# A transformer trunk with RWKV, attention, gMLP and feed-forward layers

A Trainium2 kernel in Tile, and a series of changes to it. Each change is traced through the code, then its result is given.

The kernel keeps 512 tokens of 1024 channels in SBUF and forms each large product from three float32r matmuls on high and low parts, most of them made by `split`. In `rwkv_in`, 48 projection steps (three projections, two halves, eight channel blocks) run on TensorE, and `pump` is called twice per step to advance generators held in `queue` and `inv`. `post_k` and `post_r` normalise keys and form head sums, while `inverse` inverts the triangular chunk matrices with PSUM tiles from the two-slot pool `scp`. `rwkv_scan` then walks two groups of eight chunks, advancing the remaining generator in its own `pump`. Instructions are traced in the Python order of the generator steps, and semaphores are derived from the tiles each instruction reads and writes.

## The inputs

The reference program's inputs, by name, type and shape:

~~~text
x: float32 [1, 512, 1024]
mem: float32 [1, 256, 1024]
mem_norm: float32 [1024]
mem_w_kv: float32 [1024, 2048]
ffn1_norm: float32 [2, 1024]
ffn1_w_in: float32 [2, 1024, 5632]
ffn1_w_out: float32 [2, 2816, 1024]
mix_norm: float32 [2, 1024]
xattn_norm: float32 [2, 1024]
xattn_wq: float32 [2, 1024, 1024]
xattn_wo: float32 [2, 1024, 1024]
ffn2_norm: float32 [2, 1024]
ffn2_w_in: float32 [2, 1024, 5632]
ffn2_w_out: float32 [2, 2816, 1024]
rwkv_mu: float32 [1, 6, 1024]
rwkv_w_rkv: float32 [1, 1024, 3072]
rwkv_w0: float32 [1, 1024]
rwkv_w1: float32 [1, 1024, 64]
rwkv_w2: float32 [1, 64, 1024]
rwkv_a0: float32 [1, 1024]
rwkv_a1: float32 [1, 1024, 64]
rwkv_a2: float32 [1, 64, 1024]
rwkv_g1: float32 [1, 1024, 160]
rwkv_g2: float32 [1, 160, 1024]
rwkv_k_k: float32 [1, 1024]
rwkv_k_a: float32 [1, 1024]
rwkv_r_k: float32 [1, 16, 64]
rwkv_ln_w: float32 [1, 1024]
rwkv_ln_b: float32 [1, 1024]
rwkv_w_o: float32 [1, 1024, 1024]
gmlp_w_uv: float32 [1, 1024, 4096]
gmlp_v_norm: float32 [1, 2048]
gmlp_w_s: float32 [1, 16, 128, 128]
gmlp_b_s: float32 [1, 16, 128]
gmlp_w_o: float32 [1, 2048, 1024]
final_norm: float32 [1024]
~~~

## The kernel

This version passes the check below. Parts that the changes do not touch are left out, as marked.

~~~python
import math
from contextlib import ExitStack
import numpy as np
import concourse.bass as bass
import concourse.tile as tile
from concourse import mybir
F32 = mybir.dt.float32
F32R = mybir.dt.float32r
AF = mybir.ActivationFunctionType
ALU = mybir.AluOpType
PSUM = bass.MemoryType.PSUM
DRAM = bass.MemoryType.DRAM
P = 128
C = 1024
T = 512
NT = T // P
KC = C // P
NF = 22
NMEM = 256
N_L1 = KC * 288
HID = 2048
CH = 64
NCH = T // CH
RMS_EPS = 1e-6
GN_EPS = 64e-5
DECAY = math.exp(-0.5)
MU, W0, A0, KK, KA, RK, VN = 0, 6, 7, 8, 9, 10, 11
NCOL = 13
I_ID, I_MA, I_M32, I_IND, I_SEL = 0, 128, 256, 288, 512
NCON = 640
FFN_GROUPS = (range(0, 6), range(6, 14), range(14, 22))
class Trunk:
    def __init__(self, ctx, tc, ins, out, plan):
        self.tc, self.nc, self.ins, self.out = tc, tc.nc, ins, out
        self.ctx = ctx
        self.plan = plan
        self.defer = []
        nc = self.nc
        self.const = ctx.enter_context(tc.tile_pool(name="const", bufs=1))
        self.dram = ctx.enter_context(tc.tile_pool(name="dram", bufs=1, space=DRAM))
        self.small = ctx.enter_context(tc.tile_pool(name="small", bufs=2))
        self.con = self.const.tile([P, NCON], F32, name="con")
        nc.sync.dma_start(self.con, ins["consts"])
        self.cols = self.const.tile([P, NCOL, KC], F32, name="cols")
        nc.sync.dma_start(self.cols, ins["cols"])
        self.mhalf = self.const.tile([P, 32], F32, name="mhalf")
        nc.gpsimd.memset(self.mhalf, -0.5)
        self.ident = self.con[:, I_ID : I_ID + P]
        self.kv_scr = [self.dram.tile([P, 1024], F32, name=f"kv_scr{h}") for h in range(4)]
        self.m_scr = self.dram.tile([2, P, 1024], F32, name="m_scr")
        self.mem_todo = True
        self.x_scr = self.dram.tile([NT, P, C], F32, name="x_scr")
    def pool(self, stack, name, bufs, side=None, space=None):
        kw = dict(name=name, bufs=bufs, reuse_waits="tile")
        if side:
            kw["side"] = side
        if space:
            kw["space"] = space
        return stack.enter_context(self.tc.tile_pool(**kw))
    def open_w(self, stack, raw, split):
        self.wraw = self.pool(stack, "wraw", raw)
        self.wspl = self.pool(stack, "wspl", split)
    def open_main(self, stack):
        self.psp = self.pool(stack, "psp", 8, space=PSUM)
        self.open_w(stack, 3, 5)
        self.xp = self.pool(stack, "xp", 1)
        self.actp = self.pool(stack, "actp", 2)
        self.t2 = self.pool(stack, "t2", 2)
        self.tA = self.pool(stack, "tA", 2)
        self.gp = self.pool(stack, "gp", 1)
    def psum(self):
        return self.psp.tile([P, 512], F32, tag="ps", name="ps")
    def act_tile(self, name):
        hi = self.actp.tile([P, KC, T], F32R, tag="a_hi", name=name + "_hi")
        lo = self.actp.tile([P, KC, T], F32R, tag="a_lo", name=name + "_lo")
        return hi, lo
    def split(self, hi, lo, src, eng=None):
        self.nc.scalar.copy(hi, src)
        for i in range(0, hi.shape[-1], 512) if eng is self.nc.gpsimd else ():
            s = slice(i, i + 512)
            eng.tensor_tensor(lo[:, s], src[:, s], hi[:, s].bitcast(F32), ALU.subtract)
        if eng is not self.nc.gpsimd:
            self.nc.vector.tensor_tensor(lo, src, hi.bitcast(F32), ALU.subtract)
    def wload(self, src, n=1024, eng=None):
        raw = self.wraw.tile([P, n], F32, tag="raw", name="wraw")
        self.nc.sync.dma_start(raw, src)
        hi = self.wspl.tile([P, n], F32R, tag="whi", name="whi")
        lo = self.wspl.tile([P, n], F32R, tag="wlo", name="wlo")
        self.split(hi, lo, raw, eng)
        return hi, lo
    def mm3(self, ps, l, r, start, stop):
        mm = self.nc.tensor.matmul
        mm(ps, l[0], r[0], start=start, stop=False)
        mm(ps, l[0], r[1], start=False, stop=False)
        mm(ps, l[1], r[0], start=False, stop=stop)
    def gemm_a(self, ps, w, act, n0=0, n1=T, nk=KC):
        for k in range(nk):
            self.mm3(
                ps[:, n0:n1],
                [q[:, k * P : (k + 1) * P] for q in w],
                [q[:, k, n0:n1] for q in act],
                k == 0,
                k == nk - 1,
            )
    def gemm_b(self, act, src, nch, evac, nt=NT, nbs=2, stag=0, lead=0, first=None):
        nk = 2 * nch
        for nb in range(nbs):
            ps = [self.psum() for _ in range(nt)]
            st = stag if nb == nbs - 1 else nch if lead and nb == 0 else 0
            def step(t, ch, w):
                for a in range(2):
                    k = 2 * ch + a
                    self.mm3(
                        ps[t],
                        [q[:, k, t * P : (t + 1) * P] for q in act],
                        [q[:, a * 512 : (a + 1) * 512] for q in w],
                        k == 0,
                        k == nk - 1,
                    )
            for ch in range(nch - st):
                w = self.wload(src(nb, ch))
                for t in range(nt):
                    step(t, ch, w)
            ws = [self.wload(src(nb, ch)) for ch in range(nch - st, nch)]
            if first and nb == 0:
                first()
            for t in range(nt):
                for i, w in enumerate(ws):
                    step(t, nch - st + i, w)
                if self.defer and st and (nb or t >= lead - 1 or not lead):
                    self.flush(1)
                evac(t, nb, ps[t])
    def bcast_row(self, pool, row, n, tag):
        t = pool.tile([P, n], F32, tag=tag, name=tag)
        self.nc.scalar.dma_start(t, row.partition_broadcast(P))
        return t
    def sumsq(self, src, n, eps, prev=None):
        nc = self.nc
        for i in range(0, src.shape[-1], 512):
            junk = self.t2.tile([P, 512], F32, tag="t2b", name="junk")
            ss = self.small.tile([P, 1], F32, tag="ss", bufs=4, name="ss")
            nc.scalar.activation(junk, src[:, i : i + 512], AF.Square, accum_out=ss)
            ms = self.small.tile([P, 1], F32, tag="ms", bufs=8, name="ms")
            nc.vector.tensor_scalar(ms, ss, 1.0 / n, eps if prev is None else prev, ALU.mult, ALU.add)
            prev = ms
        return prev
    def rsqrt(self, ms):
        rs = self.small.tile([P, 1], F32, tag="rs", bufs=4, name="rs")
        self.nc.gpsimd.tensor_tensor(rs, ms, self.mhalf[:, 0:1], ALU.pow)
        return rs
    def rstd(self, src, n, eps):
        return self.rsqrt(self.sumsq(src, n, eps))
    def norm_t(self, src, gain, dst, ms=None, xn=None):
# ... lines 154 to 156 left out
        xn = self.tA.tile([P, 1024], F32, tag="xn", name="xn") if xn is None else xn
# ... lines 158 to 160 left out
        def transposes():
            for h in range(2):
                ps = self.psum()
                for j in range(4):
                    k = 4 * h + j
                    nc.tensor.transpose(ps[:, j * P : (j + 1) * P], xn[:, k * P : (k + 1) * P], self.ident)
                dst(h, ps.rearrange("p (k t) -> p k t", k=4))
        return transposes
    def norm_into(self, act, t, src, gain, ms=None):
        def dst(h, ps):
            sl = (slice(None), slice(4 * h, 4 * h + 4), slice(t * P, (t + 1) * P))
            self.split(act[0][sl], act[1][sl], ps)
        return self.norm_t(src, gain, dst, ms)
    def load_x(self, src):
        self.x = self.xp.tile([P, NT, C], F32, tag="x", name="x")
        for t in range(NT):
            self.nc.sync.dma_start(self.x[:, t, :], src[t])
    def begin(self, i):
# ... lines 179 to 185 left out
        if kind == "rwkv":
            self.hT = self.r1.tile([P, KC, T + 1], F32, tag="h", name="hT")
            self.nc.gpsimd.memset(self.hT[:, :, 0:1], 0.0)
            self.pre = self.r1.tile([P, N_L1 + 2 * C], F32, tag="L", name="pre")
# ... lines 190 to 192 left out
    def norm_next(self, i, t, ms=None):
# ... lines 194 to 196 left out
        if kind == "final":
            ms = self.sumsq(src, C, RMS_EPS) if ms is None else self.sumsq(src[:, 512:], C, RMS_EPS, ms)
            rs = self.rsqrt(ms)
            y = self.tA.tile([P, 1024], F32, tag="xn", name="y")
# ... lines 201 to 207 left out
            def dst(h, ps):
                nc.scalar.copy(self.hT[:, 4 * h : 4 * h + 4, 1 + t * P : 1 + (t + 1) * P], ps)
# ... lines 210 to 214 left out
        def evac(t, nb, ps):
            xs = self.x[:, t, nb * 512 : (nb + 1) * 512]
            if scale == 1.0:
                self.nc.vector.tensor_tensor(xs, ps, xs, ALU.add)
            else:
                self.nc.vector.scalar_tensor_tensor(xs, ps, scale, xs, ALU.mult, ALU.add)
            if final and nb == 0:
                if t == 0:
                    self.begin(nxt)
                mss[t] = self.sumsq(xs, C, RMS_EPS)
            if final and nb == 1:
                self.defer.append(self.norm_next(nxt, t, mss[t]))
        mss = {}
        return evac
    def flush(self, n=None):
        for _ in range(len(self.defer) if n is None else n):
            self.defer.pop(0)()
    def ffn(self, l, which, nxt):
# ... lines 233 to 236 left out
        def finish(hT, j, pg, pu):
            s = self.t2.tile([P, T], F32, tag="t2a", name="silu")
            nc.scalar.activation(s, pg, AF.Silu)
            h = self.t2.tile([P, T], F32, tag="t2b", name="h")
            nc.vector.tensor_tensor(h, pu, s, ALU.mult)
            self.split(hT[0][:, j, :], hT[1][:, j, :], h)
# ... lines 243 to 276 left out
    def mem_prep(self):
        nc = self.nc
        self.mem_todo = False
        gain = self.tA.tile([P, C], F32, tag="xn", name="mgain")
        nc.scalar.dma_start(gain, self.ins["mem_norm"].partition_broadcast(P))
        for t in range(2):
            m = self.tA.tile([P, C], F32, tag="m", name="m")
            nc.scalar.dma_start(m, self.ins["mem"][t * P : (t + 1) * P, :])
            def dst(h, ps, t=t):
                o = self.t2.tile([P, 4, P], F32, tag="t2a", name="mo")
                nc.scalar.copy(o, ps)
                d = self.m_scr[h].rearrange("p (k t) -> p k t", k=4)
                nc.scalar.dma_start(d[:, :, t * P : (t + 1) * P], o)
            self.defer.append(self.norm_t(m, gain, dst, xn=m))
    def mem_load(self):
        mT = self.r1.tile([P, 2, KC, NMEM], F32R, tag="h", name="mT")
        for i in range(4):
            raw = self.wraw.tile([P, 512], F32, tag="raw", name="mraw")
            self.nc.sync.dma_start(raw, self.m_scr[i // 2][:, (i % 2) * 512 : (i % 2) * 512 + 512])
            self.split(*[mT[:, j, 2 * i : 2 * i + 2, :].rearrange("p k t -> p (k t)") for j in range(2)], raw)
        self.mT = mT[:, 0], mT[:, 1]
    def mem_k(self):
# ... lines 299 to 301 left out
        for i in range(2 * KC):
# ... lines 303 to 318 left out
            if h == 1:
                o = self.mst.tile([P, NMEM], F32, tag="kst", name="kst")
                nc.scalar.copy(o, ps[:, :NMEM])
                nc.sync.dma_start(self.kv_scr[f // 2][:, (f % 2) * 256 : (f % 2) * 256 + 256], o)
    def mem_v(self):
# ... lines 324 to 326 left out
        for i in range(2 * KC):
# ... lines 328 to 336 left out
            if k == KC - 1:
                for t in range(2):
                    for j in range(2):
                        o = self.mst.tile([P, 256], F32, tag="kst", name="vst")
                        nc.scalar.copy(o, ps[t][:, j * 256 : (j + 1) * 256])
                        nc.sync.dma_start(self.kv_scr[2 * nb + j][:, 512 + t * 256 : 768 + t * 256], o)
    def attn(self, l, nxt):
# ... lines 344 to 347 left out
        with ExitStack() as st:
# ... lines 349 to 364 left out
            def scores(h):
                kv[h] = self.wload(self.kv_scr[h])
                out = []
                for tp in range(2):
# ... lines 369 to 380 left out
                    mx = self.small.tile([P, 2], F32, tag="mx", name="mx")
                    nc.vector.tensor_reduce(mx, ps3, mybir.AxisListType.X, ALU.max)
                    nm = self.small.tile([P, 2], F32, tag="nm", name="nm")
                    nc.vector.tensor_scalar(nm, mx, -1.0 / 16.0, None, ALU.mult)
                    sm = self.small.tile([P, 2], F32, tag="sm", name="sm")
                    p = smp.tile([P, 2, NMEM], F32, tag="p", name="p")
# ... lines 387 to 395 left out
                    rc = self.small.tile([P, 2], F32, tag="rc", name="rc")
# ... lines 397 to 401 left out
            def values(h, p):
                ph = ptp.tile([P, 2, T], F32R, tag="ph", name="ph")
                pl = ptp.tile([P, 2, T], F32R, tag="pl", name="pl")
# ... lines 405 to 426 left out
    def gmlp(self, l, nxt):
# ... lines 428 to 430 left out
        with ExitStack() as st:
            vp = self.pool(st, "vp", 1)
            v = vp.tile([P, NT, HID], F32, name="v")
            ws = vp.tile([P, 16, P], F32, name="ws")
            bs = vp.tile([P, 16, P], F32, name="bs")
# ... lines 436 to 440 left out
            def evac_v(t, nb, ps):
                nc.scalar.activation(v[:, t, nb * 512 : (nb + 1) * 512], ps, AF.Gelu_apprx_tanh)
                if nb == 3:
                    rs = self.rstd(v[:, t, :], HID, RMS_EPS)
                    nc.vector.tensor_scalar(v[:, t, :], v[:, t, :], rs, None, ALU.mult)
            self.gemm_b(nT, lambda nb, ch: ins["gmlp_w_v"][nb, ch], 4, evac_v, nbs=4, lead=2)
            for half in range(2):
                us = self.act_tile("us")
                for j in range(8):
# ... lines 450 to 452 left out
                    u = self.t2.tile([P, T], F32, tag="t2a", name="u")
# ... lines 454 to 463 left out
                    m = self.t2.tile([P, NT, P], F32, tag="t2b", name="m")
# ... lines 465 to 476 left out
                self.gemm_b(
# ... lines 478 to 480 left out
                    self.add_x(1.0, half == 1, nxt),
                    stag=4 if half == 1 else 0,
                )
    def rwkv(self, st):
        nc = self.nc
        r2 = self.pool(st, "r2", 1)
        self.AR = r2.tile([P, KC, NCH, P], F32, name="AR")
        self.BK = r2.tile([P, KC, NCH, P], F32, name="BK")
        self.D = r2.tile([P, KC, NCH], F32, name="D")
        self.bon = r2.tile([P, NT, 16], F32, name="bon")
        self.sg = r2.tile([P, T], F32, name="sg"), r2.tile([32, T], F32, name="sg2")
        self.TT = [r2.tile([P, 32, 64], F32, name="TT0"), None]
        self.ivp = self.pool(st, "ivp", 1)
        scp = self.pool(st, "scp", 2, side="right", space=PSUM)
        self.sc = lambda: scp.tile([P, 512], F32, tag="sc", name="sc")
# ... lines 496 to 499 left out
    def rwkv_in(self, st, prologue):
# ... lines 501 to 503 left out
        AR, BK = self.AR, self.BK
# ... lines 505 to 508 left out
        tp = self.pool(tmps, "tp", 2)
        mm = nc.tensor.matmul
        act = nc.scalar.activation
        omu = self.const.tile([P, 6, KC], F32, name="omu")
        nc.vector.tensor_scalar(omu, self.cols[:, 0:6, :], -1.0, 1.0, ALU.mult, ALU.add)
        oka = self.const.tile([P, KC], F32, name="oka")
        nc.vector.tensor_scalar(oka, self.cols[:, KA, :], -1.0, 1.0, ALU.mult, ALU.add)
        nkk = self.const.tile([P, KC], F32, name="nkk")
        nc.vector.tensor_scalar(nkk, self.cols[:, KK, :], -1.0, None, ALU.mult)
        ind = self.const.tile([P, 224], F32R, name="ind")
        nc.vector.tensor_copy(ind, self.con[:, I_IND : I_IND + 224])
        sel = self.const.tile([P, P], F32R, name="sel")
        nc.vector.tensor_copy(sel, self.con[:, I_SEL : I_SEL + P])
        c3 = lambda ap: ap.rearrange("p (c t) -> p c t", c=NCH)
        halves = (slice(0, 64), slice(64, 128))
        def xmix(m, ct):
            t1 = tp.tile([P, T], F32, tag="xm1", name="xm1")
            act(t1, hT[:, ct, 0:T], AF.Identity, scale=col(MU + m, ct))
            xm = tp.tile([P, T], F32, tag="xm2", name="xm2")
            nc.vector.scalar_tensor_tensor(
                xm, hT[:, ct, 1 : T + 1], omu[:, m, ct : ct + 1], t1, ALU.mult, ALU.add
            )
            return xm
        ep_ = self.pool(tmps, "ep_", 1)
        def tmp(tag, dt=F32):
            return ep_.tile([P, T + 1], dt, tag=tag, name=tag, bufs=1 + (tag[0] == "s"))
        with ExitStack() as sl:
            lp = self.pool(sl, "lora", 1)
            lx = self.pool(sl, "lx", 6)
            scm, twa = tmp("fe")[:, :T], tmp("em")[:, :T]
            nc.gpsimd.memset(scm, 1.0)
            nc.gpsimd.memset(c3(scm)[:, :, 0:1], 0.0)
            w2 = lp.tile([P, C], F32, name="w2")
            nc.scalar.dma_start(w2, ins["lora_2"])
            w2s = [lp.tile([P, C], F32R, name=f"w2{i}") for i in range(2)]
            self.split(*w2s, w2)
            tws = [lp.tile([P, T], F32R, name=f"tw{i}") for i in range(2)]
            w1 = self.pre[:, :N_L1].rearrange("p (k m) -> p k m", k=KC)
            pwa, pg, pg2 = [self.psum() for _ in range(3)]
            for half in range(2):
                s = slice(256 * half, 256 * half + 256)
                for ct in range(KC):
                    f = dict(start=ct == 0, stop=ct == KC - 1)
                    h = hT[:, ct, 256 * half + 1 : 256 * half + 257]
                    dx = lx.tile([P, 256], F32, tag="dx", bufs=3, name="dx")
                    nc.gpsimd.tensor_tensor(dx, hT[:, ct, s], h, ALU.subtract)
                    xw, xa, xg = [lx.tile([P, 256], F32, tag="xm", name="xm") for _ in range(3)]
                    for m, z in ((1, xw), (4, xa), (5, xg)):
# ... lines 557 to 569 left out
            L = self.r1.tile([P, KC, T], F32, tag="L", name="L")
            for ct in range(KC):
                cs = slice(ct * P, ct * P + P)
                ps = self.psum()
                self.mm3(ps, [z[0:64, cs] for z in w2s], [z[0:64] for z in tws], True, True)
                s = lx.tile([P, T], F32, tag="s", bufs=2, name="s")
                act(s, ps, AF.Sigmoid, bias=col(W0, ct))
                nc.vector.tensor_tensor_scan(L[:, ct, :], scm, s, 0.0, ALU.mult, ALU.add)
                ps = self.psum()
                self.mm3(ps, [z[64:128, cs] for z in w2s], [z[64:128] for z in tws], True, True)
                act(AR[:, ct, :, 64:128], c3(ps), AF.Sigmoid, bias=col(A0, ct))
            act(self.D, L.rearrange("p k (c t) -> p k c t", c=NCH)[:, :, :, CH - 1], AF.Exp, scale=-DECAY)
        xsp = self.pool(st, "xsp", 8, side="right")
        queue, inv = [], [self.inverse(0), self.inverse(1)]
        now = [0]
        ready, ahead = [False, False], list(range(8))
        def pump(n=1):
            for _ in range(n):
                while queue:
                    if next(queue[0], 1) is None:
                        break
                    queue.pop(0)
            if inv[0] is not None:
                if ready[0] and now[0] >= 0 and next(inv[0], 1) is not None:
                    inv[0] = None
            elif inv[1] is not None and ready[1] and (ahead or self.ttp):
                ahead[:1] = []
                if next(inv[1], 1) is not None:
                    inv[1] = None
        def headsums(ps, parts, eng):
            vs, hs = {}, {}
            for i in range(6):
                if i < 4:
                    vs[i] = parts(i)
                if 0 <= i - 2 < 4:
                    l = ind[:, 32 * (5 - i) : 32 * (5 - i) + P]
                    for j, z in enumerate(hs.pop(i - 2)):
                        mm(ps, l, z, start=i == 2 and j == 0, stop=i == 5 and j == 1)
                if 0 <= i - 1 < 4:
                    hs[i - 1] = tmp("sh", F32R)[:, :T], tmp("sl", F32R)[:, :T]
                    self.split(*hs[i - 1], vs.pop(i - 1), eng)
                yield
        def post_k(nb):
            pn = acc.tile([P, 512], F32, tag="acc", name="pn")
            def part(i):
                ct = 4 * nb + i
                raw, a = AR[:, ct, :, 0:64], AR[:, ct, :, 64:128]
                sq = tmp("sq")[:, :T]
                act(c3(sq), raw, AF.Square, scale=col(KK, ct))
                fe, em = tmp("fe")[:, :T], tmp("em")[:, :T]
                act(em, L[:, ct, :], AF.Exp, scale=DECAY)
                act(c3(fe), a, AF.Identity, scale=col(KA, ct), bias=oka[:, ct : ct + 1])
                nc.vector.tensor_tensor(fe, fe, em, ALU.mult)
                nc.gpsimd.tensor_tensor(a, a, c3(em), ALU.mult)
                for par, rows in enumerate(halves):
                    ko = 64 - 64 * par
                    eng = nc.gpsimd if par else nc.vector
                    eng.tensor_tensor(BK[rows, ct, :, ko : ko + 64], raw[rows], c3(fe[rows]), ALU.mult)
                return sq
            yield from headsums(pn, part, nc.vector)
            n1 = tmp("sq")[:, :T]
            nc.vector.tensor_scalar(n1, pn, 1e-24, None, ALU.max)
            n2 = tmp("fe")[:, :T]
            nc.vector.transpose(n2, n1)
            n3 = tmp("em")[:, :T]
            nc.gpsimd.memset(n3, 0.0)
            b3 = lambda ap: ap.rearrange("p (b h) -> p b h", b=16)[:, :, 0:2]
            yield
            act(b3(n2), b3(n2), AF.Sqrt)
            nc.vector.reciprocal(b3(n3), b3(n2))
            yield
            n4 = tmp("sq")[:, :T]
            nc.vector.transpose(n4, n3)
            ih = tmp("sh", F32R)[:, :T]
            il = tmp("sl", F32R)[:, :T]
            self.split(ih, il, n4)
            yield
            yield
            for i in range(4):
                ct = 4 * nb + i
                rs = slice(32 * i, 32 * i + 32)
                ps = sc()
                mm(ps, sel[rs], ih[rs], start=True, stop=False)
                mm(ps, sel[rs], il[rs], start=False, stop=True)
                ep = tmp("em")
                act(ep[:, 1:], L[:, ct, :], AF.Exp, scale=-DECAY)
                nc.gpsimd.memset(c3(ep[:, 0:T])[:, :, 0:1], 1.0)
                kn = tmp("fe")[:, :T]
                raw, a = AR[:, ct, :, 0:64], AR[:, ct, :, 64:128]
                nc.vector.scalar_tensor_tensor(c3(kn), raw, nkk[:, ct : ct + 1], c3(ps), ALU.mult, ALU.mult)
                nc.gpsimd.tensor_tensor(raw, c3(kn), c3(ep[:, 0:T]), ALU.mult)
                for par, rows in enumerate(halves):
                    bo = 64 * par
                    nc.vector.scalar_tensor_tensor(
                        BK[rows, ct, :, bo : bo + 64], a[rows], -1.0, c3(kn[rows]), ALU.mult, ALU.mult
                    )
                yield
            ready[nb] = True
        def post_r(nb):
            pb = acc.tile([P, 512], F32, tag="acc", name="pb")
            def part(i):
                ct = 4 * nb + i
                ep = tmp("em")[:, :T]
                act(ep, L[:, ct, :], AF.Exp, scale=-DECAY)
                r = AR[:, ct, :, 64:128]
                nc.vector.tensor_tensor(r, r, c3(ep), ALU.mult)
                q = tmp("sq")[:, :T]
                for par, rows in enumerate(halves):
                    ko = 64 - 64 * par
                    nc.vector.scalar_tensor_tensor(
                        c3(q[rows]),
                        r[rows],
                        self.cols[rows, RK, ct : ct + 1],
                        BK[rows, ct, :, ko : ko + 64],
                        ALU.mult,
                        ALU.mult,
                    )
                return q
            yield from headsums(pb, part, nc.gpsimd)
            bs = tmp("sq")[:, :T]
            nc.vector.tensor_copy(bs, pb)
            yield
            ps = sc()
            for t in range(NT):
                nc.tensor.transpose(ps[:, t * P : (t + 1) * P], bs[:, t * P : (t + 1) * P], self.ident)
            nc.vector.tensor_copy(
                self.bon[:, :, 8 * nb : 8 * nb + 8].rearrange("p t (i h) -> p t i h", i=4),
                ps.rearrange("p (t i h) -> p t i h", t=NT, i=4)[:, :, :, 0:2],
            )
        def evac_k(nb, f, ps):
            nc.scalar.copy(AR[:, 4 * nb + f, :, 0:64], c3(ps))
            if f == 3:
                queue.append(post_k(nb))
        def evac_r(nb, f, ps):
            if f == 0:
                while not ready[nb]:
                    pump()
            nc.scalar.copy(AR[:, 4 * nb + f, :, 64:128], c3(ps))
            if f == 3:
                queue.append(post_r(nb))
        def evac_v(nb, t, ps):
            if nb == 0 and t == 0:
                while queue:
                    pump()
                tmps.close()
                self.v = self.r1.tile([P, NT, C], F32, tag="L", name="v")
            nc.scalar.copy(self.v[:, t, nb * 512 : (nb + 1) * 512], ps)
            if nb == 0 and t == 3:
                queue.append(prologue())
        projs = ((2, 1, evac_k), (0, 0, evac_r), (3, 2, evac_v))
        steps = [(p, nb, k) for p in range(3) for nb in range(2) for k in range(KC)]
        xs, ws = {}, {}
        def prepare(i):
            if i >= len(steps):
                return
            p, nb, k = steps[i]
            m, wi, _ = projs[p]
            ws[i] = self.wload(ins["rwkv_w_rkv"][wi, nb, k // 2][:, (k % 2) * 512 : (k % 2) * 512 + 512], 512, nc.gpsimd if p == 2 or (p == 1 and k % 9 == 1) else nc.vector)
            if nb == 0:
                xm = xmix(m, k)
                xh = xsp.tile([P, 2, T], F32R, tag="xs", name="xs")
                nc.scalar.copy(xh[:, 0], xm)
                nc.gpsimd.tensor_tensor(xh[:, 1], xm, xh[:, 0].bitcast(F32), ALU.subtract)
                xs[p, k] = xh[:, 0], xh[:, 1]
        prepare(0)
        prepare(1)
        for i, (p, nb, k) in enumerate(steps):
            if k == 0:
                ps = [self.psum() for _ in range(4)]
            x, w = xs[p, k], ws.pop(i)
            for f in range(4):
                fs = slice(f * P, (f + 1) * P)
                if p == 2:
                    self.mm3(ps[f], [z[:, fs] for z in x], w, k == 0, k == KC - 1)
                else:
                    self.mm3(ps[f], [z[:, fs] for z in w], x, k == 0, k == KC - 1)
            prepare(i + 2)
            now[0] = i
            pump()
            pump()
            if k == KC - 1:
                for f in range(4):
                    projs[p][2](nb, f, ps[f])
        while queue or inv[0] is not None:
            pump()
        return inv[1] or iter(())
    def inverse(self, q):
        nc = self.nc
        AR, BK, ivp = self.AR, self.BK, self.ivp
        sc = lambda: self.sc()
        rows = (slice(0, 64), slice(64, 128))
        m32 = self.con[:, I_M32 : I_M32 + 32]
        MD = ivp.tile([P, 32, 32], F32, tag="MD", name="MD")
        LT = ivp.tile([P, 32, 32], F32, tag="LT", name="LT")
        for k in range(4):
            ct = 4 * q + k
            ps = sc().rearrange("p (h t) -> p h t", h=8)
            for c in range(NCH):
                for par in range(2):
                    r0 = 64 * par
                    nc.tensor.matmul(
                        ps[r0 : r0 + 32, c, :],
                        BK[rows[par], ct, c, r0 : r0 + 32],
                        AR[rows[par], ct, c, 0:64],
                        start=True,
                        stop=True,
                    )
                    nc.tensor.matmul(
                        ps[r0 + 32 : r0 + 64, c, 0:32],
                        BK[rows[par], ct, c, r0 + 32 : r0 + 64],
                        AR[rows[par], ct, c, 32:64],
                        start=True,
                        stop=True,
                    )
            hs = slice(8 * k, 8 * k + 8)
            nc.vector.tensor_tensor(
                MD[:, hs, :], ps[:, :, 0:32], m32.unsqueeze(1).to_broadcast([P, 8, 32]), ALU.mult
            )
            for r0 in (0, 64):
                nc.scalar.copy(LT[r0 : r0 + 32, hs, :], ps[r0 : r0 + 32, :, 32:64])
            yield
        M2 = ivp.tile([P, 32, 32], F32, tag="M2", name="M2")
        nc.vector.transpose(M2, MD.rearrange("p h t -> p t h"))
        X = ivp.tile([P, 32, 32], F32, tag="X", name="X")
        nc.gpsimd.memset(X, 0.0)
        nc.gpsimd.memset(X.rearrange("p t s -> p (t s)")[:, 0:1024:33], 1.0)
        nc.vector.tensor_copy(X[:, 1:32, 0:1], M2[:, 1:32, 0:1])
        work = 0
        for s in range(1, 31):
            n = 31 - s
            tmp = ivp.tile([P, 256], F32, tag="tmp", name="tmp")
# ... lines 801 to 810 left out
            if work > 380:
                work = 0
                yield
        if self.TT[q] is None:
            self.TT[q] = self.ttp.tile([P, 32, 64], F32, name="TT1")
        TT = self.TT[q]
        A2 = ivp.tile([P, 32, 32], F32, tag="MD", name="A2")
        H = ivp.tile([P, 32, 32], F32, tag="M2", name="H")
        nc.vector.transpose(A2.rearrange("p h s -> p s h"), X.rearrange("p t s -> p s t"))
        yield
        XT = ivp.tile([P, 32, 32], F32, tag="M2", name="XT")
        nc.vector.transpose(XT.rearrange("p h t -> p t h"), X)
        yield
        for r0 in (0, 64):
            r1 = r0 + 32
            nc.scalar.copy(TT[r0 : r0 + 32, :, 0:32], XT[r0 : r0 + 32])
            nc.scalar.copy(TT[r1 : r1 + 32, :, 32:64], XT[r1 : r1 + 32])
            nc.gpsimd.memset(TT[r1 : r1 + 32, :, 0:32], 0.0)
        yield
        for step in range(2):
            for b in range(4):
                ps = sc().rearrange("p (h t) -> p h t", h=16)
                hs = slice(8 * b, 8 * b + 8)
                for h in range(8 * b, 8 * b + 8):
                    for r0 in (0, 64):
                        r1 = r0 + 32
                        if step == 0:
                            o, l, r = ps[r1 : r1 + 32, h % 8, :], LT[r0:r1, h, :], A2[r0:r1, h, :]
                        else:
                            o, l, r = ps[r0:r1, h % 8, :], H[r1 : r1 + 32, h, :], TT[r1 : r1 + 32, h, 32:64]
                        nc.tensor.matmul(o, l, r, start=True, stop=True)
                for r0 in (0, 64):
                    r1 = r0 + 32
                    if step == 0:
                        nc.scalar.copy(H[r1 : r1 + 32, hs, :], ps[r1 : r1 + 32, 0:8])
                    else:
                        nc.scalar.copy(TT[r0:r1, hs, 32:64], ps[r0:r1, 0:8])
                yield
    def rwkv_scan(self, st):
        nc, ins = self.nc, self.ins
        AR, BK, D = self.AR, self.BK, self.D
        sg, sg2 = self.sg
        sc = self.sc
        rows = (slice(0, 64), slice(64, 128))
        mm = nc.tensor.matmul
        cof = lambda q: slice(4 * q, 4 * q + 4)
        def load_par(q):
            p4 = c1.tile([P, 4, 512], F32, tag="par", name="par")
            hs = slice(512 * q, 512 * q + 512)
            for i, k in enumerate(("rwkv_ln_w", "rwkv_ln_b")):
                nc.scalar.dma_start(p4[:, i], ins[k][hs].partition_broadcast(P))
            nc.scalar.dma_start(p4[:, 2], ins["rwkv_g2"][0:P, hs])
            nc.scalar.dma_start(p4[:32, 3], ins["rwkv_g2"][P:160, hs])
            return p4
        def load_v(n):
            q, c = divmod(n, NCH)
            t, tr = c // 2, slice((c % 2) * 64, (c % 2) * 64 + 64)
            SV = cps[n % 2].tile([P, 2, 4, 64], F32, tag="SV", name="SV")
            AV = cps[n % 2].tile([P, 2, 4, 64], F32, tag="AV", name="AV")
            vv = self.v[tr, t, 512 * q : 512 * q + 512].rearrange("p (k a i) -> p a k i", k=4, a=2)
            for par in range(2):
                nc.sync.dma_start(SV[rows[1 - par], par], vv[:, par])
                nc.sync.dma_start(AV[rows[1 - par], par], vv[:, par])
                if c == 0:
                    nc.gpsimd.memset(SV[rows[par], par], 0.0)
            return SV, AV
        def new_m(n):
            return cps[n % 2].tile([P, 2, 4, P], F32, tag="M", name="M")
        def score(n, M, par):
            q, c = divmod(n, NCH)
            ps = sc().rearrange("p (k j) -> p k j", k=4)
            for i in range(4):
                ct = 4 * q + i
                mm(ps[:, i], BK[rows[par], ct, c, :], AR[rows[par], ct, c, :], start=True, stop=True)
            mA = self.con[:, I_MA : I_MA + P].unsqueeze(1).to_broadcast([P, 4, P])
            nc.vector.tensor_tensor(M[:, par], ps, mA, ALU.mult)
            nc.scalar.copy(M[rows[par], par, :, 0:64], AR[rows[par], cof(q), c, 0:64])
            nc.scalar.copy(rz[n % 2][rows[par], par], AR[rows[par], cof(q), c, 64:128])
        def decayed(n):
            q, c = divmod(n, NCH)
            b = BK[:, cof(q), c, :]
            nc.gpsimd.tensor_tensor(b, b, D[:, cof(q), c : c + 1].to_broadcast([P, 4, P]), ALU.mult)
        def turned(n):
            q, c = divmod(n, NCH)
            ps = sc()
            for i in range(4):
                nc.tensor.transpose(ps[:, i * P : (i + 1) * P], BK[:, 4 * q + i, c, :], self.ident)
            BT = cps[n % 2].tile([P, 4, P], F32, tag="BT", name="BT")
            nc.scalar.copy(BT.rearrange("p k j -> p (k j)"), ps)
            return BT
        def gate(t, q, p4):
# ... lines 902 to 914 left out
            gw = c1.tile([P, 512], F32, tag="gw", name="gw")
# ... lines 916 to 918 left out
        def epilogue(t, q, py):
            y3 = py.rearrange("p (h i) -> p h i", h=8)
            bc = lambda ap: ap.unsqueeze(2).to_broadcast([P, 8, 64])
            small = lambda tag: self.small.tile([P, 8], F32, tag=tag, name=tag)
# ... lines 923 to 928 left out
            f = c1.tile([P, 512], F32, tag="yc", name="yc")
            yc = f.rearrange("p (h i) -> p h i", h=8)
            nc.vector.tensor_tensor(yc, y3, bc(mn), ALU.subtract)
            sq = c1.tile([P, 512], F32, tag="sq", name="sq")
# ... lines 933 to 944 left out
        def prologue():
# ... lines 946 to 949 left out
            M = new_m(0)
# ... lines 951 to 958 left out
            BT = turned(0)
            yield
        def new_set():
            cps.append(self.pool(st, f"cp{len(cps)}", 1))
            rz.append(cps[-1].tile([P, 2, 4, 64], F32, name="rz"))
            nc.gpsimd.memset(rz[-1], 0.0)
# ... lines 965 to 976 left out
        def sm():
            return smp.tile([P, 2, 64], F32, tag="sm", name="sm")
        fill = self.mem_k()
        side, gates, gws = [], [], {}
        def pump():
            for s in side, gates:
                if s and next(s[0], 1) is not None:
                    s.pop(0)
            next(inv1, None)
# ... lines 986 to 988 left out
        for n in range(2 * NCH):
# ... lines 990 to 997 left out
            SV, AV = cur
# ... lines 999 to 1002 left out
            for s in range(2):
# ... lines 1004 to 1008 left out
                e1 = cq.tile([P, 2, 64], F32, tag="e1", bufs=3, name="e1")
# ... lines 1010 to 1033 left out
            if not last:
                S1D = cq.tile([P, 4, 64], F32, tag="S0D", name="S0D")
                for s in range(2):
# ... lines 1037 to 1048 left out
                    for par in range(2):
                        r = rows[par]
                        dst = nx[0][r, par, cs, :]
                        if S0D is None:
                            nc.vector.tensor_copy(dst, p3[r])
                        else:
                            nc.vector.tensor_tensor(dst, p3[r], S0D[r, cs, :], ALU.add)
                if c + 2 < NCH:
                    for par in range(2):
                        r = rows[par]
                        nc.gpsimd.tensor_tensor(
                            S1D[r],
                            nx[0][r, par],
# ... lines 1062 to 1064 left out
                S0D = S1D
            else:
                S0D = None
            next(fill, None)
            pump()
            if c % 2 == 0:
                gates.append(gate(c // 2, q, p4))
                py = yp.tile([P, 512], F32, tag="y", name="y")
            t0 = (c % 2) * 64
            for i in range(4):
                for par in range(2):
                    o = py[t0 : t0 + 64, (2 * i + par) * 64 : (2 * i + par) * 64 + 64]
                    mm(o, rz[n % 2][:, par, i, :], SV[:, par, i, :], start=True, stop=False)
                    mm(o, M[:, par, i, 64:128], AV[:, par, i, :], start=False, stop=True)
            if c % 2 == 1:
                side.append(epilogue(c // 2, q, py))
# ... lines 1081 to 1084 left out
            if not end and c + 2 != NCH:
                BT = turned(n + 1)
            next(fill, None)
            pump()
            cur, M = nx, nm
# ... lines 1090 to 1093 left out
    def rwkv_out(self, nxt):
        nc = self.nc
        yT = self.act_tile("yT")
        def turn(t):
            def go():
                for h in range(2):
                    ps = self.psum()
                    for j in range(4):
                        k = 4 * h + j
                        nc.tensor.transpose(ps[:, j * P : (j + 1) * P], self.v[:, t, k * P : (k + 1) * P], self.ident)
                    sl = (slice(None), slice(4 * h, 4 * h + 4), slice(t * P, (t + 1) * P))
                    self.split(yT[0][sl], yT[1][sl], ps.rearrange("p (k t) -> p k t", k=4))
            return go
        self.defer = [turn(t) for t in range(NT)]
        self.flush(2)
        self.gemm_b(
            yT,
            lambda nb, ch: self.ins["rwkv_w_o"][nb, ch],
            4,
            self.add_x(1.0, True, nxt),
            stag=4,
            lead=1,
# ... lines 1116 to 1146 left out
PLAN = [
# ... lines 1148 to 1157 left out
def _consts():
    p = np.arange(P)[:, None]
    c = np.zeros((P, NCON), np.float32)
    c[:, I_ID : I_ID + P] = np.eye(P)
    t = np.arange(64)[None, :]
    c[:, I_MA : I_MA + 64] = (p % 64) < t
    c[:, I_MA + 64 : I_MA + 128] = (p % 64) <= t
    c[:, I_M32 : I_M32 + 32] = (p % 32) < t[:, :32]
    for par in range(2):
        c[64 * par : 64 * par + 64, I_IND + 96 + par] = 1
        c[par::32, I_SEL + 64 * par : I_SEL + 64 * par + 64] = 1
    return c
def _layout(a):
    a = {k: np.asarray(v) for k, v in a.items()}
    cc = np.ascontiguousarray
    def a_type(w):
        k, n = w.shape[-2] // P, w.shape[-1] // P
        w = w.reshape(*w.shape[:-2], k, P, n, P)
        d = w.ndim
        w = w.transpose(*range(d - 4), d - 2, d - 3, d - 4, d - 1)
        return cc(w.reshape(*w.shape[:-2], k * P))
    def b_type(w):
        k, n = w.shape[-2] // 256, w.shape[-1] // 512
        w = w.reshape(*w.shape[:-2], k, 2, P, n, 512)
        d = w.ndim
        w = w.transpose(*range(d - 5), d - 2, d - 5, d - 3, d - 4, d - 1)
        return cc(w.reshape(*w.shape[:-2], 1024))
    col = lambda v: v.reshape(-1, KC, P).transpose(2, 0, 1)
    o = {
# ... lines 1187 to 1204 left out
        "mem_w_v": b_type(a["mem_w_kv"][:, C:]),
        "rwkv_w_rkv": b_type(a["rwkv_w_rkv"][0].reshape(C, 3, C).transpose(1, 0, 2)),
        "lora_1": cc(
            np.concatenate([a["rwkv_w1"][0], a["rwkv_a1"][0], a["rwkv_g1"][0]], axis=1)
# ... lines 1209 to 1232 left out
def build(tc, ins, out, plan=PLAN):
    with ExitStack() as ctx:
        Trunk(ctx, tc, ins, out, plan).run()
def kernel(**inputs):
    import concourse.bacc as _bacc
    from concourse.bass_utils import run_bass_kernel_spmd as _run
    nc = _bacc.Bacc("TRN2", target_bir_lowering=False, num_devices=1)
    arrays, args = {}, {}
    for name, a in _layout(inputs).items():
        arrays[f"in_{name}_dram"] = a
        args[name] = nc.dram_tensor(
            f"in_{name}_dram", a.shape, mybir.dt.from_np(a.dtype), kind="ExternalInput"
        ).ap()
    out = nc.dram_tensor("out_0_dram", (T, C), F32, kind="ExternalOutput").ap()
# ... lines 1247 to 1251 left out
~~~

## The check

Each version is built for the chip and then run in the instruction-level simulator with its race detector on. The run must end, and the outputs must be finite and agree with the reference within bounds. A version can fail by a data race (a PSUM bank conflict among them), a semaphore race, a deadlock, NaN or inf, wrong values, a read of memory that it has not written, or a refusal by the build. The simulator fills memory that was never written with NaN and refuses most reads of bytes that still belong to an earlier tile. Tile gives a tile its slot at its first write; tiles of one tag take their slots in the order in which the code first writes them, while other ready work may be reordered; a deadlock over slots is found when the kernel is built.

## Change 1, to the kernel above

~~~diff
--- before.py
+++ after.py
@@ -619,7 +619,7 @@
                 fe, em = tmp("fe")[:, :T], tmp("em")[:, :T]
                 act(em, L[:, ct, :], AF.Exp, scale=DECAY)
                 act(c3(fe), a, AF.Identity, scale=col(KA, ct), bias=oka[:, ct : ct + 1])
-                nc.vector.tensor_tensor(fe, fe, em, ALU.mult)
+                (nc.gpsimd if nb else nc.vector).tensor_tensor(fe, fe, em, ALU.mult)
                 nc.gpsimd.tensor_tensor(a, a, c3(em), ALU.mult)
                 for par, rows in enumerate(halves):
                     ko = 64 - 64 * par
@@ -672,7 +672,7 @@
                 ep = tmp("em")[:, :T]
                 act(ep, L[:, ct, :], AF.Exp, scale=-DECAY)
                 r = AR[:, ct, :, 64:128]
-                nc.vector.tensor_tensor(r, r, c3(ep), ALU.mult)
+                nc.gpsimd.tensor_tensor(r, r, c3(ep), ALU.mult)
                 q = tmp("sq")[:, :T]
                 for par, rows in enumerate(halves):
                     ko = 64 - 64 * par
@@ -765,22 +765,17 @@
             ct = 4 * q + k
             ps = sc().rearrange("p (h t) -> p h t", h=8)
             for c in range(NCH):
-                for par in range(2):
-                    r0 = 64 * par
-                    nc.tensor.matmul(
-                        ps[r0 : r0 + 32, c, :],
-                        BK[rows[par], ct, c, r0 : r0 + 32],
-                        AR[rows[par], ct, c, 0:64],
-                        start=True,
-                        stop=True,
-                    )
-                    nc.tensor.matmul(
-                        ps[r0 + 32 : r0 + 64, c, 0:32],
-                        BK[rows[par], ct, c, r0 + 32 : r0 + 64],
-                        AR[rows[par], ct, c, 32:64],
-                        start=True,
-                        stop=True,
-                    )
+                for o, n in ((0, 64), (32, 32)):
+                    for r0, r in zip((o, o + 64), rows):
+                        nc.tensor.matmul(
+                            ps[r0 : r0 + 32, c, 0:n],
+                            BK[r, ct, c, r0 : r0 + 32],
+                            AR[r, ct, c, 64 - n : 64],
+                            start=True,
+                            stop=True,
+                        )
+                if c == 3:
+                    yield
             hs = slice(8 * k, 8 * k + 8)
             nc.vector.tensor_tensor(
                 MD[:, hs, :], ps[:, :, 0:32], m32.unsqueeze(1).to_broadcast([P, 8, 32]), ALU.mult
~~~

The change moves two multiplies in `post_k` and `post_r` to GpSimd, reorders the first matmuls of `inverse`, and adds a yield after `c == 3`. Two things are to be checked: whether the two `sc` slots suffice while `inverse` holds a partly written `ps` across that yield, and whether the reordered matmuls write the same regions of `ps` from the same `BK` and `AR` slices.

`scp` has 2 slots. `post_k(0)` is queued after `i = 7` and yields 14 times, so its fifteenth call sets `ready[0]` in the first pump of `i = 15`. `inverse(0)` makes its 8 advances through the `k` loop in `i = 15` to `18`, while `post_k(1)` is not yet queued or is in `headsums` and draws no `sc` tile. Of the 66 pumps from `i = 15` to `47` it takes at most 50 (8 + 30 + 3 + 8 yields and its end). `inverse(1)` therefore spends its 8 `ahead` calls there and stops after `k = 3`, the last `ps` read of its `k` loop. While it holds a slot, `post_r`, `score` and `turned` each issue a tile's read before the next draw, so one slot serves them.

With `o = 0`, rows from 0 and 64 get columns 0:64 from `AR` 0:64; with `o = 32`, rows from 32 and 96 get 0:32 from `AR` 32:64. These are the removed lines' four regions and operands. The Trainium skill's PSUM page says a first matmul clears bits, not data, so their order loses nothing. `MD` and `LT` read only written words. The moved multiplies (that of `post_k` at `nb = 1` alone) read and write SBUF tiles, which GpSimd can reach.

Verdict: it passes the check.

Result: the version passed the check.

## Change 2, to the kernel above

~~~diff
--- before.py
+++ after.py
@@ -581,7 +581,6 @@
             act(self.D, L.rearrange("p k (c t) -> p k c t", c=NCH)[:, :, :, CH - 1], AF.Exp, scale=-DECAY)
         xsp = self.pool(st, "xsp", 8, side="right")
         queue, inv = [], [self.inverse(0), self.inverse(1)]
-        now = [0]
         ready, ahead = [False, False], list(range(8))
         def pump(n=1):
             for _ in range(n):
@@ -589,8 +588,8 @@
                     if next(queue[0], 1) is None:
                         break
                     queue.pop(0)
-            if inv[0] is not None:
-                if ready[0] and now[0] >= 0 and next(inv[0], 1) is not None:
+            if inv[0] is not None and ready[0]:
+                if next(inv[0], 1) is not None:
                     inv[0] = None
             elif inv[1] is not None and ready[1] and (ahead or self.ttp):
                 ahead[:1] = []
@@ -724,7 +723,7 @@
                 return
             p, nb, k = steps[i]
             m, wi, _ = projs[p]
-            ws[i] = self.wload(ins["rwkv_w_rkv"][wi, nb, k // 2][:, (k % 2) * 512 : (k % 2) * 512 + 512], 512, nc.gpsimd if p == 2 or (p == 1 and k % 9 == 1) else nc.vector)
+            ws[i] = self.wload(ins["rwkv_w_rkv"][wi, nb, k // 2][:, (k % 2) * 512 : (k % 2) * 512 + 512], 512, nc.gpsimd if p == 2 else nc.vector)
             if nb == 0:
                 xm = xmix(m, k)
                 xh = xsp.tile([P, 2, T], F32R, tag="xs", name="xs")
@@ -744,7 +743,6 @@
                 else:
                     self.mm3(ps[f], [z[:, fs] for z in w], x, k == 0, k == KC - 1)
             prepare(i + 2)
-            now[0] = i
             pump()
             pump()
             if k == KC - 1:
~~~

The change removes `now`, folds `ready[0]` into the outer test of `pump`, and moves the weight split at `p == 1`, `k == 1` to VectorE. Two things are to be checked: whether `ready[1]` can become true only after `inv[0]` has become eligible to run, so `inverse(1)` never starts first, and whether `split` on VectorE yields the same `lo`.

Of the generators in `queue`, `pump` advances only `queue[0]`, and pops it when it has ended. `post_k(0)` is appended after `i = 7` and `post_k(1)` after `i = 15`, and `ready[nb] = True` is the last statement of each. With 14 yields and two pumps a step, `ready[0]` is set in the first pump of `i = 15` and `ready[1]` in the first pump of `i = 23`. Before `i = 15` the new `elif` is reached, but `ready[1]` is false there. Afterwards the first test holds until `inv[0] = None`, so `inverse(1)` cannot start first. `now[0]` only ever held 0 or a step index, so `now[0] >= 0` was always true.

`k % 9 == 1` holds only for `k = 1`, which is `i = 17` and `i = 25`. With `n = 512` the GpSimd loop made one slice; VectorE subtracts the same `hi.bitcast(F32)` from the same `src` into `lo`, after the ScalarE copy that writes `hi`. Both inputs start at partition 0, so in the same quadrant, as the Trainium skill's VectorE page asks of two SBUF inputs. `prepare(i + 2)` follows the matmuls of step `i`, so the slot awaited belongs to matmuls already issued.

Verdict: it passes the check.

Result: the version passed the check.

## Change 3, on top of change 2

This one passes the check and is taken as given; later changes start from it.

~~~diff
--- before.py
+++ after.py
@@ -26,8 +26,8 @@
 DECAY = math.exp(-0.5)
 MU, W0, A0, KK, KA, RK, VN = 0, 6, 7, 8, 9, 10, 11
 NCOL = 13
-I_ID, I_MA, I_M32, I_IND, I_SEL = 0, 128, 256, 288, 512
-NCON = 640
+I_ID, I_MA, I_MB, I_M32, I_IND, I_SEL = 0, 128, 256, 384, 416, 640
+NCON = 768
 FFN_GROUPS = (range(0, 6), range(6, 14), range(14, 22))
 class Trunk:
     def __init__(self, ctx, tc, ins, out, plan):
@@ -581,7 +581,7 @@
             act(self.D, L.rearrange("p k (c t) -> p k c t", c=NCH)[:, :, :, CH - 1], AF.Exp, scale=-DECAY)
         xsp = self.pool(st, "xsp", 8, side="right")
         queue, inv = [], [self.inverse(0), self.inverse(1)]
-        ready, ahead = [False, False], list(range(8))
+        ready, ahead = [False, False], list(range(16))
         def pump(n=1):
             for _ in range(n):
                 while queue:
@@ -1160,6 +1160,8 @@
     t = np.arange(64)[None, :]
     c[:, I_MA : I_MA + 64] = (p % 64) < t
     c[:, I_MA + 64 : I_MA + 128] = (p % 64) <= t
+    for par in range(2):
+        c[64 * par : 64 * par + 64, I_MB + 64 * par : I_MB + 64 * par + 64] = p[:64] <= t
     c[:, I_M32 : I_M32 + 32] = (p % 32) < t[:, :32]
     for par in range(2):
         c[64 * par : 64 * par + 64, I_IND + 96 + par] = 1
~~~

## Change 4, on top of change 3

~~~diff
--- before.py
+++ after.py
@@ -581,7 +581,7 @@
             act(self.D, L.rearrange("p k (c t) -> p k c t", c=NCH)[:, :, :, CH - 1], AF.Exp, scale=-DECAY)
         xsp = self.pool(st, "xsp", 8, side="right")
         queue, inv = [], [self.inverse(0), self.inverse(1)]
-        ready, ahead = [False, False], list(range(16))
+        ready, ahead = [False, False], list(range(8))
         def pump(n=1):
             for _ in range(n):
                 while queue:
@@ -1164,7 +1164,7 @@
         c[64 * par : 64 * par + 64, I_MB + 64 * par : I_MB + 64 * par + 64] = p[:64] <= t
     c[:, I_M32 : I_M32 + 32] = (p % 32) < t[:, :32]
     for par in range(2):
-        c[64 * par : 64 * par + 64, I_IND + 96 + par] = 1
+        c[64 * par : 64 * par + 64, I_IND + par] = 1
         c[par::32, I_SEL + 64 * par : I_SEL + 64 * par + 64] = 1
     return c
 def _layout(a):
~~~

The change shortens `ahead` to 8 entries and writes the head indicator at column `I_IND + par` instead of `I_IND + 96 + par`. Two things are to be checked: whether each of the four windows of `ind` that `headsums` slices holds the indicator at the output rows of its own part, and whether `inverse(1)` completes `TT[1]` before `rwkv_scan` reads it.

`ind` copies `con[:, I_IND : I_IND + 224]`, so its ones now stand in columns 0 and 1. `headsums` takes parts 0 to 3 with `l` starting at columns 96, 64, 32 and 0, and column m of a window becomes output row m. Only the last window holds ones, at rows 0 and 1. `pn` therefore has part 3's sums in rows 0 and 1, and zero in rows 32, 33, 64, 65, 96 and 97, where `rs` looks up parts 1 to 3.

The `ALU.max` with 1e-24, the square root and the reciprocal turn those zeros into 1e12. `kn`, and through it `AR` and `BK`, carries that factor for three of four `ct`, and `MD` and `M2` carry 1e24. In `inverse(0)`, `X` holds `M2`'s column 0, and a triangular inverse needs products of two such entries. In `tmp` at `s = 1` that is a factor of 1e48, above fp32's 3.4e38, so 24 of each 32 rows receive inf.

`inverse(1)` starts only after `inv[0] = None`, so the shorter `ahead` acts later than this overflow.

Verdict: it produces NaN or inf.

Result: the version produced NaN or inf.

~~~text
NonfiniteError: tmp_3859 has 2880 nonfinite elements, 37.5%
~~~
